# A change to a kernel

A Trainium2 kernel in raw Bass. Each change is traced through the code before it is run; then its result is given, and at the end why.

## The inputs

From the reference program:

~~~python
D_MODEL = 2048
BATCH = 1
SEQ = 512
DEPTH = 1
S5_WIDTH = D_MODEL // 4
S5_GROUP = 16
S5_GROUPS = S5_WIDTH // S5_GROUP
S5_STATE = 64
S5_DT_MIN = 1e-3
S5_DT_MAX = 1e-1
POOL_WIDTH = D_MODEL // 4
POOL_WINDOWS = (2, 4, 8, 16)
POOL_NGROUPS = len(POOL_WINDOWS)
POOL_GROUP = POOL_WIDTH // POOL_NGROUPS
GLA_HEADS = 4
GLA_V_WIDTH = D_MODEL // 2
GLA_K_WIDTH = GLA_V_WIDTH // 2
GLA_DK = GLA_K_WIDTH // GLA_HEADS
GLA_DV = GLA_V_WIDTH // GLA_HEADS
GLA_GATE_RANK = 16
GLA_TAU = 16.0
GLA_CHUNK = 64
MIX_WIDTH = S5_WIDTH + POOL_WIDTH + GLA_V_WIDTH
IN_SPLITS = (S5_WIDTH, POOL_WIDTH, GLA_K_WIDTH, GLA_K_WIDTH, GLA_V_WIDTH, GLA_GATE_RANK, GLA_V_WIDTH)
IN_WIDTH = sum(IN_SPLITS)
D_FF = 5632
CONV_WIDTH = 3
PLE_DIM = 256
EPS = 1e-6
kernel_name = "hymba_s5_pool_gla_hybrid"
~~~

The reference program's inputs, by name, type and shape:

~~~text
x: float32 [1, 512, 2048]
p: float32 [1, 1, 512, 256]
norm_mix_w: float32 [1, 2048]
w_in: float32 [1, 2048, 4112]
s5_a_re: float32 [1, 32, 64]
s5_a_im: float32 [1, 32, 64]
s5_log_dt: float32 [1, 32]
s5_b_re: float32 [1, 32, 64, 16]
s5_b_im: float32 [1, 32, 64, 16]
s5_c_re: float32 [1, 32, 16, 64]
s5_c_im: float32 [1, 32, 16, 64]
s5_d: float32 [1, 512]
s5_w_glu: float32 [1, 512, 512]
s5_b_glu: float32 [1, 512]
pool_w: float32 [1, 4, 128, 128]
pool_scale: float32 [1, 512]
gla_w_a2: float32 [1, 16, 512]
gla_b_a: float32 [1, 512]
gla_norm_w: float32 [1, 256]
w_out: float32 [1, 2048, 2048]
norm_ffn_w: float32 [1, 2048]
w_up: float32 [1, 2048, 11264]
conv_w: float32 [1, 3, 5632]
conv_b: float32 [1, 5632]
w_down: float32 [1, 5632, 2048]
norm_ple_w: float32 [1, 2048]
w_ple: float32 [1, 256, 2048]
w_pg: float32 [1, 2048, 2048]
final_norm_w: float32 [2048]
~~~

## The kernel

This version passes the check below. Parts that the changes do not touch are left out, as marked.

~~~python
from contextlib import ExitStack, contextmanager
import math
import concourse.bass as bass
from concourse import mybir
P = 128
SEQ = 512
D = 2048
KT = D // P
D_FF = 5632
FT = D_FF // P
QUARTERS = 4
QT = FT // QUARTERS
# ... lines 13 to 46 left out
FAST = FT - STD_PAIRS
PRODUCTS = 7
# ... lines 49 to 51 left out
HALF_K = KT // 2
RING = 4
BLOCK = HALF_K * P
A11, S3, S2, S1, A12, A22, S4 = range(PRODUCTS)
# ... lines 56 to 58 left out
GATES = KT // 2
# ... lines 60 to 115 left out
def build(nc, A):
    with ExitStack() as ctx:
        def sb(name, shape, dt=F32, where=ctx):
            return where.enter_context(nc.sbuf_tensor(name, shape, dt))
        def sem(name):
            return ctx.enter_context(nc.semaphore(name))
# ... lines 122 to 125 left out
        fast_x = ExitStack()
        xb = {b: sb(f"x_block{b}", [P, HALF_K, 2, HALF_T], F32R, fast_x) for b in (S1, A12, A22, S4)}
        fast_x.close()
        down_x = ExitStack()
        mid_b = [sb(f"mid_b_{h}", [P, QT, SEQ], F32R, down_x) for h in ("hi", "lo")]
        mid_raw = sb("mid_raw", [P, 2 * MID_SLOTS, SEQ], where=down_x)
        down_x.close()
        gate_x = ExitStack()
        gb = {b: sb(f"gate_block{b}", [P, HALF_K, 2, HALF_T], F32R, gate_x) for b in (A12, A22, S4, S1)}
        gate_x.close()
        ple_x = ExitStack()
        sb("ple_edge", [P, 16 * SEQ], where=ple_x)
        ple_stage = sb("ple_stage", [P, PLE_SLOTS, SEQ], where=ple_x)
        p_hi = sb("p_hi", [P, PLE_KT, SEQ], F32R, ple_x)
        sb("ple_edge_b", [P, 6 * SEQ], where=ple_x)
        p_raw = sb("p_raw", [P, PLE_KT, SEQ], where=ple_x)
        ple_x.close()
# ... lines 143 to 145 left out
        w_hi = [sb(f"w_hi{s}", [P, D], F32R) for s in range(2)]
        w_lo = [sb(f"w_lo{s}", [P, D], F32R) for s in range(2)]
        Y = sb("Y", [P, KT, SEQ])
# ... lines 149 to 155 left out
        mix = ExitStack()
        QKV = sb("QKV", [P, KT, SEQ], where=mix)
        causal = sb("causal_sb", [P, P], U32, mix)
        low_rank = sb("low_rank", [COPIES * 2 * RANK, SEQ], where=mix)
# ... lines 160 to 162 left out
        s5 = ExitStack()
        Q = [sb(f"Q{s}", [P, 2, PER_BATCH, STEPS + 1, 32], where=s5) for s in range(2)]
        intra = sb("intra", [P, PER_BATCH, P], where=s5)
        drive = [sb(f"drive{z}", [P, PER_BATCH, P], where=s5) for z in range(2)]
        y_blocks = sb("y_blocks", [P, PER_BATCH, BLOCKS], where=s5)
        s5s = sb("s5s", [P, 20, PAIRS], where=s5)
        powers = sb("powers", [P, 2, PAIRS, STEPS + 1], where=s5)
        back = sb("back", [P, 2, PAIRS, STEPS], where=s5)
        s5.close()
        gla = ExitStack()
        log_a = sb("log_a", [P, SEQ], where=gla)
        e_buf = sb("e_buf", [P, SEQ], where=gla)
        k_dec = sb("k_dec", [P, SEQ], where=gla)
        k_tok = sb("k_tok", [P, 4, P], where=gla)
        sc = sb("sc", [P, 4, P], where=gla)
        k_cross = sb("k_cross", [P, SPANS, CHUNK], where=gla)
        S = sb("S", [P, SPANS - 1, DV], where=gla)
        decay = sb("decay", [P, CHUNKS], where=gla)
        corr = sb("corr_sb", [P, POOL_TILES, 16], where=gla)
        span_decay = sb("span_decay", [P, SPANS], where=gla)
        gla.close()
        mix.close()
        outp = ExitStack()
        x_res = sb("x_res", [P, KT, SEQ], where=outp)
        outp.close()
        gate_s = ExitStack()
        for b in (A11, S3, S2):
            gb[b] = sb(f"gate_block{b}", [P, HALF_K, 2, HALF_T], F32R, gate_s)
        gate_s.close()
        fast_s = ExitStack()
        sb("edge_s", [P, 72], where=fast_s)
        for b in (S3, S2, A11):
            xb[b] = sb(f"x_block{b}", [P, HALF_K, 2, HALF_T], F32R, fast_s)
        fast_s.close()
        fast_t = ExitStack()
        sb("edge_t", [P, 72], where=fast_t)
        sb("x_block_S3_place", [P, 2 * HALF_K, HALF_T], where=fast_t)
        t3 = sb("t3", [P, HALF_K, HALF_T], where=fast_t)
        fast_t.close()
        mid_a = [sb(f"mid_a_{h}", [P, QT, SEQ], F32R) for h in ("hi", "lo")]
        sq = sb("sq", [P, SEQ])
        ss = sb("ss", [P, SEQ])
        sb("edge_p", [P, P])
        parts_p = ExitStack()
        sb("p_edge", [P, 2 * SEQ], where=parts_p)
        p_lo = sb("p_lo", [P, PLE_KT, SEQ], F32R, parts_p)
        parts_p.close()
        conv_acc = sb("conv_acc", [P, SEQ])
        silu_g = sb("silu_g", [P, SEQ])
        val = sb("val", [P, SEQ])
# ... lines 213 to 228 left out
        first_k, second_k = slice(0, HALF_K), slice(HALF_K, KT)
# ... lines 230 to 232 left out
        x_of = {S3: T3, S2: T2, A11: B11, S1: T1, A12: B21, A22: T4, S4: B22}
# ... lines 234 to 276 left out
        lo_made = sem("lo_made")
# ... lines 278 to 362 left out
        s3_made = sem("s3_made")
        s1_in, S1_FROM = y_in[2:4], 16 * PER_BATCH
        s1_made = sem("s1_made")
        s_made = sem("s_made")
        blk_hi = sem("blk_hi")
        blk_lo = sem("blk_lo")
# ... lines 369 to 399 left out
        gb_hi, GB_HI = xb_hi_made, PRODUCTS
        gb_lo, GB_LO = xb_lo_made, PRODUCTS
        h_back, H_BACK = s5_in, 80
        raw_in, RAW_IN = {A11: x_in[0], S3: x_in[1], A12: x_in[2], A22: x_in[3]}, 16
        g_sums, G_SUMS = s_made, 2 * FAST + 1
# ... lines 405 to 424 left out
        def num(i, each, at):
            return at if i is None else each * i + at
        def ring(tensors, c, b, rows=False):
            slot = (PRODUCTS * c + b) % RING
            block = tensors[(1, 0)[slot // 2]][:, slot % 2 * BLOCK:(slot % 2 + 1) * BLOCK]
            return block.rearrange("p (k t) -> p k t", t=HALF_T) if rows and b == S1 and c else block
        def raw_block(c, b):
# ... lines 432 to 440 stand in the diff
        def sums_made(c, b):
            return {S2: 2 * c + min(c, 1) + 1, S1: 2, S4: 2 * c + 3}[b]
        def place(c, b, part=0, width=1):
            at = {A11: 0, A12: 0, S2: 1, S1: 2, S4: 2, S3: 3, A22: 3}[b]
            return bank[(4, 0)[c % 2] + at][:, part * HALF_T:(part + width) * HALF_T]
        def mid_chunk(m):
# ... lines 447 to 449 left out
        def mid_from(q, t):
            if q == 0:
                return Y[:, HALF_K + t if t < HALF_K else t - 3, :]
# ... lines 453 to 469 left out
        def _(sp):
# ... lines 471 to 492 left out
            for n in range(IN_TILES):
# ... lines 494 to 506 left out
                src = A["w_in_g"] if n == N_G else A["w_in"][n - (n > N_G)]
                if n == 0:
                    sp.dma_start(params[:], A["params"]).then_inc(params_in, 16)
                    for g in range(len(X_GROUPS) - 1):
                        gs = slice(X_GROUPS[g], X_GROUPS[g + 1])
                        sp.dma_start(Y[:, gs, :], A["x"][:, gs, :]).then_inc(x_in[g], 16)
# ... lines 513 to 518 left out
                if n == 1:
                    sp.dma_start(ident[:], A["ident"]).then_inc(s5_in, 16)
                    sp.dma_start(iota_t, A["iota"][:, 0:BLOCKS]).then_inc(s5_in, 16)
                    for c in range(2):
                        sp.dma_start(B_in[c], A["s5_b"][:, c, :]).then_inc(s5_in, 16)
                    sp.dma_start(CM.rearrange("p z (i r) -> p z i r", r=32), A["s5_c"]).then_inc(s5_in, 16)
                    sp.dma_start(causal[:], A["causal"]).then_inc(a2_in, 16)
                    sp.dma_start(w_a2[:], A["w_a2"]).then_inc(a2_in, 16)
                if n == HEAD_SLOT + 2:
                    sp.wait_ge(y_added, S5_TILES)
                    sp.dma_start(Y[:, 12:16, :], A["w_glu"]).then_inc(glu_in, 16)
                    sp.dma_start(corr[:], A["corr"]).then_inc(a2_in, 16)
                if n == HEAD_SLOT + 5:
                    sp.wait_ge(glu_done, 4)
                    sp.dma_start(w_pool, A["w_pool"]).then_inc(wpool_in, 16)
# ... lines 534 to 536 left out
            sp.dma_start(x_res[:, 0:2, :], A["x"][:, 0:2, :]).then_inc(xres_in[0], 16)
# ... lines 538 to 541 left out
            for i in range(1, KT // 2):
# ... lines 543 to 545 left out
                sp.dma_start(x_res[:, two, :], A["x"][:, two, :]).then_inc(xres_in[i % 2], 16)
                keep_h(i - 1)
            for s in range(2):
                weights(STD0 + s, 0, A["w_up"][s], W_FULL)
            keep_h(KT // 2 - 1)
            for n in range(2, 2 * STD_PAIRS):
                weights(STD0 + n, 0, A["w_up"][n], W_FULL)
            def up_in_raw(i, c):
                src = [A["w_up"][num(i, 2 * FAST_UNROLL, 2 * (c + STD_PAIRS) + z)] for z in range(2)]
                if i is not None or c >= 2:
                    sp.wait_ge(blk_lo, num(i, FAST_UNROLL * PRODUCTS, PRODUCTS * (c - 1)))
                for z in range(2):
                    sp.dma_start(up_raw[c % 2][z], src[z]).then_inc(up_in[c % 2], 16)
                if i is not None or c:
                    if i is None and c == 1:
                        sp.wait_ge(xb_lo_made, A12 + 2)
                    sp.dma_start(s1_raw[c % 2], src[1][:, 0:BLOCK].rearrange("p (k t) -> p k t", t=HALF_T)).then_inc(s1_in[c % 2], 16)
# ... lines 563 to 572 left out
            sp.wait_ge(xb_lo_made, PRODUCTS)
            sp.wait_ge(mid_out, 16 * QT)
            sp.wait_ge(blk_lo, PRODUCTS * (FAST - 1))
            sp.dma_start(Y[:, 8:12, :], mid_dram[0:4].rearrange("t p n -> p t n")).then_inc(first_mid_in[0], 16)
            for s in range(2):
                weights(DOWN0 + s, 0, A["w_down"][s], W_DOWN, free=False)
            sp.wait_ge(blk_lo, PRODUCTS * (FAST - 1) + S1 + 1)
            sp.dma_start(Y[:, 12:16, :], mid_dram[4:8].rearrange("t p n -> p t n")).then_inc(first_mid_in[1], 16)
            sp.wait_ge(blk_lo, PRODUCTS * FAST)
            sp.dma_start(Y[:, 5:HALF_K, :], mid_dram[HALF_K:QT].rearrange("t p n -> p t n")).then_inc(first_mid_in[2], 16)
            sp.dma_start(Y[:, 0:5, :], h_dram[:, 0:5, :]).then_inc(h_in[0], 16)
            def rest_of_h():
                sp.wait_ge(mid_lo_made, QT)
                sp.dma_start(Y[:, 5:HALF_K, :], h_dram[:, 5:HALF_K, :]).then_inc(h_in[1], 16)
                sp.dma_start(Y[:, HALF_K:KT, :], h_dram[:, HALF_K:KT, :]).then_inc(h_in[2], 16)
            def mid_in_raw(m):
                first, n, at = mid_chunk(m)
                if m < MID_SLOTS:
                    sp.wait_ge(product_done, PRODUCTS * FAST)
# ... lines 592 to 603 left out
            for q in range(QUARTERS):
                for i in range(KT // 2):
                    if q < QUARTERS - 1 and i < MID_CHUNKS:
                        mid_in_raw(MID_CHUNKS * q + i)
                    for s in range(2):
                        j = KT * q + 2 * i + s
                        if j >= 2:
                            weights(DOWN0 + j, 0, A["w_down"][j], W_DOWN)
                    if q == 0 and i == 1:
                        rest_of_h()
                    if q == QUARTERS - 1 and i == 0:
                        sp.wait_ge(mid_out, 16 * FT)
                        sp.wait_ge(mid_lo_made, FT)
                        sp.dma_start(p_raw[:], A["p"]).then_inc(p_landed, 16)
                    if q == QUARTERS - 1 and i >= 2:
                        park_h(i - 2)
            for s in range(2):
                weights(PLE0 + s, 0, A["w_ple"][s], W_FULL)
            park_h(KT // 2 - 2)
            park_h(KT // 2 - 1)
            def gate_raw_in(c, b):
                if c == 0:
                    sp.wait_ge(lo_made, PLE0 + (1 if b in (S3, A22) else 2))
# ... lines 627 to 637 stand in the diff
                c = n // 2
                sp.dma_start(ple_in_use[:], ple_dram[:, 2 * c + 1 - n % 2, :]).then_inc(ple_landed, 16)
            for b in (S3, A22, A11, A12):
                gate_raw_in(0, b)
            for j in range(KT):
                sp.wait_ge(ple_out, j + 1)
                sp.dma_start(ple_dram[:, j, :], ple_stage[:, j % PLE_SLOTS, :]).then_inc(ple_sent[j % PLE_SLOTS][0], 16)
            ple_all_sent(sp)
# ... lines 646 to 664 stand in the diff
                sp.wait_ge(out_made, e + 1)
                sp.dma_start(A["out"][:, POOL_OUT, in_half(e)], Y[:, POOL_OUT, in_half(e)]).then_inc(written, 16)
            for j in OUT_ORDER:
                sp.wait_ge(*((out_pool_made, j + 1) if j < POOL_OUT else (out_made, (j + 2 if j < KT - 2 else 2 * KT - 1 - j) - POOL_OUT)))
                sp.dma_start(A["out"][:, j, :], Y[:, j, :]).then_inc(written, 16)
            sp.wait_ge(written, 16 * (KT + 1))
        @block.tensor
        def _(pe):
# ... lines 673 to 676 left out
            def rank_tile(slot, out):
                for k in range(KT):
                    w = w_hi[slot][:, COPIES * 2 * k * RANK:COPIES * 2 * (k + 1) * RANK]
# ... lines 680 to 682 left out
            def tile(slot, out, x_h, x_l, kts, before=None, front=False):
                for k in range(kts):
# ... lines 685 to 687 left out
                    last = product(out, w_hi[slot][:, ks], w_lo[slot][:, ks], x_h[:, k, :], x_l[:, k, :],
# ... lines 689 to 692 left out
            def value_tile(half, s, slot):
                for j in range(SPANS):
# ... lines 695 to 697 left out
                    for kk in range(KT // V_SLOTS):
                        k, ws = V_SLOTS * s + kk, slice(kk * SEQ, (kk + 1) * SEQ)
                        last = product(bank[V_BANKS[half][j]][:], xs_hi[:, k, js], xs_lo[:, k, js], w_hi[slot][:, ws],
                                       w_lo[slot][:, ws], k == 0, k == KT - 1, onto=True)
# ... lines 702 to 939 left out
            def fast_pair(i, c, first=False):
                for b in range(PRODUCTS):
                    pe.wait_ge(blk_lo, num(i, FAST_UNROLL * PRODUCTS, PRODUCTS * c + b + 1))
# ... lines 943 to 998 left out
            def gate_pair(c):
                for b in range(PRODUCTS):
                    pe.wait_ge(blk_lo, gate_index(c, b) + 1)
                    if c == 0:
                        pe.wait_ge(gb_lo, GB_LO + 4 * HALF_K + (LATE.index(b) + 1 if b in LATE else 0))
# ... lines 1004 to 1029 left out
            pe.wait_ge(value_sq, VALUE_SQ + GATES)
# ... lines 1031 to 1036 left out
            for j in range(4):
                if j % 2 == 0:
                    pe.wait_ge(gate_sq, GATE_SQ + GATES + j // 2)
# ... lines 1040 to 1051 left out
        def _(act):
# ... lines 1053 to 1055 left out
            def w_half(c, e=0, width=W_FULL, used=0):
                landed(act, c, e)
                act.wait_ge(tile_done, 2 * e + (c - 1 - used))
                nc.scalar.activation(w_hi[c % 2][:, 0:width], w_raw[c % 2][:, 0:width], ACT.Copy).then_inc(hi_made, 1)
            def w_half_halves(n):
                landed(act, n)
                for half in range(2):
                    hs = slice(half * D // 2, (half + 1) * D // 2)
                    nc.scalar.activation(w_hi[n][:, hs], w_raw[n][:, hs],
                                         ACT.Copy).then_inc((hi_begun, hi_made)[half], 1)
            def w_half_rank():
# ... lines 1067 to 1071 left out
                nc.scalar.activation(w[:, :, :, 0, :], raw, ACT.Copy).then_inc(hi_made, 1)
            def w_first(c):
                landed(act, c)
                nc.scalar.activation(w_hi[c % 2][:], w_raw[c % 2][:], ACT.Copy).then_inc(hi_made, 1)
# ... lines 1076 to 1112 left out
            def keep_y(c):
# ... lines 1114 to 1116 left out
                nc.scalar.activation(y_blocks[:], bank[7][:].rearrange("p (i n) -> p i n", i=PER_BATCH),
                                     ACT.Copy).then_inc(y_blocks_made, 1)
# ... lines 1119 to 1145 left out
            def head_tokens(h):
                act.wait_ge(k_turned, h + 1)
                nc.scalar.activation(k_tok[:], bank[2][:].rearrange("p (j d) -> p j d", j=4),
                                     ACT.Copy).then_inc(k_tok_made, 1)
# ... lines 1150 to 1169 left out
            def split_a2():
                act.wait_ge(a2_in, 32)
                nc.scalar.activation(w_a2_parts[:], w_a2[:], ACT.Copy).then_inc(rank_hi, 1)
            def split_g():
                act.wait_ge(evacuated, N_G + 1)
                nc.scalar.activation(g_parts[:], g_lr[:], ACT.Copy).then_inc(rank_hi, 1)
# ... lines 1176 to 1203 left out
            nc.scalar.activation(rstd[:], bank[7][:], ACT.Copy).then_inc(rstd_made, 1)
# ... lines 1205 to 1280 left out
            nc.scalar.activation(rstd[:], bank[2][:], ACT.Copy).then_inc(rstd_made, 1)
            def mid_half(q, t):
                if q == 0:
                    act.wait_ge(first_mid_in[t // 4], FIRST_MID[t // 4])
                    act.wait_ge(product_done, PRODUCTS * (FAST - 1) + S2 + 1)
                else:
                    m = MID_CHUNKS * (q - 1) + t // 2
                    act.wait_ge(mid_in[m % MID_SLOTS], 16 * (m // MID_SLOTS + 1))
                    if q == 1:
                        act.wait_ge(product_done, PRODUCTS * FAST)
                    else:
                        act.wait_ge(tile_done, DOWN0 + KT * (q - 1))
                nc.scalar.activation(mids[q % 2][0][:, t, :], mid_from(q, t), ACT.Copy).then_inc(mid_hi_made, 1)
# ... lines 1294 to 1303 left out
            def x_block_half(b, made, n):
                act.wait_ge(made, n)
                nc.scalar.activation(xb[b][:, :, 0, :], x_of[b], ACT.Copy).then_inc(xb_hi_made, 1)
            def block_half(i, c, b):
# ... lines 1308 to 1310 left out
                if b == S3:
                    act.wait_ge(*((s3_made, num(i, 16 * FAST_UNROLL, 16 * c)) if c else (first_s3_made, 1)))
# ... lines 1313 to 1318 left out
                nc.scalar.activation(ring(w_hi, c, b, True), raw_block(c, b), ACT.Copy).then_inc(blk_hi, 1)
            def keep_m1(i, c):
                act.wait_ge(product_done, num(i, FAST_UNROLL * PRODUCTS, PRODUCTS * c + A11 + 1))
                if i is not None or c:
                    act.wait_ge(u2_made, num(i, FAST_UNROLL, c))
                nc.scalar.activation(m_one, place(c, A11, 0, 2), ACT.Copy).then_inc(m1_kept, 1)
            def take_c11(i, c):
                act.wait_ge(product_done, num(i, FAST_UNROLL * PRODUCTS, PRODUCTS * c + A12 + 1))
                act.wait_ge(conv_made, num(i, FAST_UNROLL, c + STD_PAIRS))
                nc.scalar.activation(c11, place(c, A12), ACT.Copy).then_inc(m1_kept, 1)
            def fast_pair(i, c, first=False, last=False):
                block_half(i, c, S1)
                if first:
                    x_block_half(A12, x_normed, KT)
                else:
                    first_tap(i, c - 1)
                block_half(i, c, A12)
                if not first:
                    silu(i, c + STD_PAIRS - 1)
                if first:
                    x_block_half(S4, x_normed, KT)
                block_half(i, c, A22)
                keep_m1(i, c)
                block_half(i, c, S4)
# ... lines 1343 to 1345 left out
                else:
                    block_half(i, c + 1, A11)
                    block_half(i, c + 1, S3)
                take_c11(i, c)
                if not last:
                    block_half(i, c + 1, S2)
            for f in range(STD_PAIRS):
                if f < STD_PAIRS - 1:
                    w_half(STD0 + 2 * f + 2)
                if f == 1:
                    x_block_half(S3, x_summed, 1)
                    x_block_half(A11, x_normed, KT)
                if f == 2:
                    x_block_half(S2, x_summed, 3)
# ... lines 1360 to 1363 left out
            block_half(None, 0, A11)
            block_half(None, 0, S3)
            act.wait_ge(front_read, KT // 2 + 1)
            x_block_half(S1, x_summed, 2)
            x_block_half(A22, x_summed, 4)
            act.wait_ge(tile_done, DOWN0)
            block_half(None, 0, S2)
# ... lines 1371 to 1377 left out
            act.wait_ge(product_done, PRODUCTS * FAST - 2)
# ... lines 1379 to 1381 left out
            act.wait_ge(product_done, PRODUCTS * FAST)
# ... lines 1383 to 1387 left out
            def scale_h(i):
                act.wait_ge(h_kept, 16 * (KT + 2 * i + 2))
                for k in (i, i + HALF_K):
                    nc.scalar.activation(Y[:, k, :], Y[:, k, :], ACT.Identity, scale=par("ple", k)).then_inc(h_scaled, 1)
                act.wait_ge(h_scaled, H_SCALED + 2 * i + 2)
                nc.scalar.activation(gb[A11][:, i, 0, :], Y[:, i, first_t], ACT.Copy).then_inc(gb_hi, 1)
            def first_sums_half(i):
                act.wait_ge(t_made, T_MADE + 4 * i + 2)
                nc.scalar.activation(gb[S1][:, i, 0, :], sum_a, ACT.Copy).then_inc(gb_hi, 1)
                nc.scalar.activation(gb[S3][:, i, 0, :], sum_b, ACT.Copy).then_inc(gb_hi, 1)
            def second_sum_half(i):
                act.wait_ge(t_made, T_MADE + 4 * i + 3)
                nc.scalar.activation(gb[S2][:, i, 0, :], sum_a, ACT.Copy).then_inc(gb_hi, 1)
            def ple_copy(j):
                if j >= PLE_SLOTS:
                    ple_row_sent(act, j - PLE_SLOTS)
                act.wait_ge(ple_done, j + 1)
                nc.scalar.activation(ple_stage[:, j % PLE_SLOTS, :], bank[3 + j % 4][:], ACT.Copy).then_inc(ple_out, 1)
            def late_half(b, src):
                act.wait_ge(t_made, T_MADE + 4 * HALF_K)
                act.wait_ge(h_scaled, H_SCALED + KT)
                if b == S4:
# ... lines 1410 to 1426 stand in the diff
                    if last_q and j == 2:
                        act.wait_ge(p_landed, P_LANDED + 16)
                        act.wait_ge(mid_lo_made, FT)
                        for k in range(PLE_KT):
                            nc.scalar.activation(p_hi[:, k, :], p_raw[:, k, :], ACT.Copy).then_inc(p_hi_made, 1)
                    c = KT * q + j + DOWN0 + 2
                    w_half(c, width=W_DOWN if c < DOWN_END else W_FULL)
# ... lines 1434 to 1456 left out
            late_half(A12, B21)
            ple_copy(6)
            ple_copy(7)
            gate_half(0, A11)
# ... lines 1461 to 1464 left out
            late_half(A22, T4)
            for j in range(11, KT):
                ple_copy(j)
            gate_half(0, S2)
            gate_half(0, S1)
            root(2, norm4[:, 1, :], norm4[:, 0, :])
            late_half(S4, B22)
# ... lines 1472 to 1484 left out
            for c in range(GATES):
                if c:
                    gate_half(c, S1)
                gate_half(c, A12)
# ... lines 1489 to 1491 left out
                gate_half(c, A22)
                if c:
                    gate_square(c, c_gate, 2 * c - 2, h_made, gate_sq)
                if c == 0:
                    act.wait_ge(rstd_spread, 3)
                    nc.scalar.activation(rstd[:], bank[2][:], ACT.Copy).then_inc(rstd_made, 1)
                gate_half(c, S4)
                if c >= 2:
                    scale_pair(c - 2)
                if c < GATES - 1:
                    gate_half(c + 1, A11)
                    gate_half(c + 1, S3)
                    gate_half(c + 1, S2)
                else:
                    scale_pair(c - 1)
                    gate_sigmoid(GATES, c_gate, gate_ready, gate_made, in_half(0))
# ... lines 1508 to 1511 left out
            act.wait_ge(value_sq, VALUE_SQ + GATES)
# ... lines 1513 to 1515 left out
            act.wait_ge(gate_sq, GATE_SQ + GATES + 1)
            scale_out(KT - 2)
            act.wait_ge(rstd_spread, 5)
            nc.scalar.activation(rstd[:], bank[7][:], ACT.Copy).then_inc(rstd_made, 1)
        @block.vector
        def _(dve):
# ... lines 1522 to 1875 left out
            def block_rest(i, c, b):
                g = num(i, FAST_UNROLL * PRODUCTS, PRODUCTS * c + b)
                dve.wait_ge(blk_hi, g + 1)
                tt(ring(w_lo, c, b, True), raw_block(c, b), ring(w_hi, c, b, True).bitcast(F32), ALU.subtract).then_inc(blk_lo, 1)
            def first_s3():
                dve.wait_ge(up_in[0], 32)
                tt(raw_block(0, S3), raw_block(0, S3), raw_block(0, A11), ALU.add).then_inc(first_s3_made, 1)
            def sum_s2(i, c):
                dve.wait_ge(blk_lo, num(i, FAST_UNROLL * PRODUCTS, PRODUCTS * c + S3 + 1))
                tt(raw_block(c, S2), raw_block(c, A22), raw_block(c, S2), ALU.add).then_inc(s_made, 1)
            def first_s1():
                dve.wait_ge(s_made, 1)
                dve.wait_ge(blk_lo, A11 + 1)
                tt(raw_block(0, S1), raw_block(0, S2), raw_block(0, S1), ALU.subtract).then_inc(s_made, 1)
            def sum_s4(i, c):
                dve.wait_ge(s_made, num(i, 2 * FAST_UNROLL, sums_made(c, S2)))
                dve.wait_ge(blk_lo, num(i, FAST_UNROLL * PRODUCTS, PRODUCTS * c + A12 + 1))
                tt(raw_block(c, S4), raw_block(c, S4), raw_block(c, S2), ALU.add).then_inc(s_made, 1)
            def join_m(i, c):
                dve.wait_ge(m1_kept, num(i, 2 * FAST_UNROLL, 2 * c + 1))
                dve.wait_ge(product_done, num(i, FAST_UNROLL * PRODUCTS, PRODUCTS * c + S2 + 1))
# ... lines 1897 to 1903 left out
            def take_c22(i, c):
                dve.wait_ge(product_done, num(i, FAST_UNROLL * PRODUCTS, PRODUCTS * c + S1 + 1))
# ... lines 1906 to 1908 left out
                tt(c22, c22, place(c, S1, 1), ALU.subtract).then_inc(c22_made, 1)
            def begin_c21(i, c):
                dve.wait_ge(product_done, num(i, FAST_UNROLL * PRODUCTS, PRODUCTS * c + A22 + 1))
                return links.inc(tt(c21, u2, place(c, A22), ALU.subtract))
            def end_c21(i, c, begun):
                dve.wait_ge(v_link, begun)
                tt(c21, c21, place(c, A22, 1), ALU.subtract).then_inc(c21_made, 1)
            def take_c11(i, c):
                dve.wait_ge(m1_kept, num(i, 2 * FAST_UNROLL, 2 * c + 2))
                tt(c11, c11, place(c, A12, 1), ALU.add).then_inc(c11_made, 1)
            def take_c12(i, c):
                dve.wait_ge(product_done, num(i, FAST_UNROLL * PRODUCTS, PRODUCTS * c + S4 + 1))
                link(tt(c12, place(c, S4), u2, ALU.subtract))
                tt(c12, c12, place(c, S4, 1), ALU.add).then_inc(c12_made, 1)
# ... lines 1923 to 2012 left out
            def add_down(q, j):
# ... lines 2014 to 2019 left out
                if q == 0 and j == HALF_K:
# ... lines 2021 to 2030 left out
            def gate_block_rest(b, i, src, n):
                dve.wait_ge(gb_hi, GB_HI + n)
                tt(gb[b][:, i, 1, :], src, gb[b][:, i, 0, :].bitcast(F32), ALU.subtract).then_inc(gb_lo, 1)
            def first_sums(i):
                dve.wait_ge(h_scaled, H_SCALED + 2 * i + 2)
                t_sum(sum_a, Y[:, i, first_t], Y[:, i, second_t])
                t_sum(sum_b, Y[:, i + HALF_K, second_t], Y[:, i, second_t])
            def first_rests(i):
                gate_block_rest(A11, i, Y[:, i, first_t], 4 * i + 1)
                dve.wait_ge(t_made, T_MADE + 4 * i + 2)
                gate_block_rest(S1, i, sum_a, 4 * i + 2)
                gate_block_rest(S3, i, sum_b, 4 * i + 3)
                dve.wait_ge(gb_lo, GB_LO + 4 * i + 2)
                t_sum(sum_a, Y[:, i + HALF_K, second_t], sum_a, ALU.add)
            def second_rest(i):
                dve.wait_ge(t_made, T_MADE + 4 * i + 3)
                gate_block_rest(S2, i, sum_a, 4 * i + 4)
                t_sum(Y[:, i, first_t], sum_a, Y[:, i + HALF_K, first_t])
                dve.wait_ge(gb_lo, GB_LO + 4 * i + 4)
# ... lines 2050 to 2070 left out
            second_rest(6)
            first_sums(7)
            first_rests(7)
            second_rest(7)
            def late_rest(b, src):
                n = 4 * HALF_K + LATE.index(b) + 1
                dve.wait_ge(gb_hi, GB_HI + n)
# ... lines 2078 to 2094 stand in the diff
                tt(c12, place(FAST + c, S4), gu2, ALU.subtract).then_inc(c12_made, 1)
                dve.wait_ge(c12_made, FAST + c + 1)
                tt(c12, c12, rstd[:, in_half(1)], ALU.mult).then_inc(gate_ready, 1)
            def gate_u(c):
                dve.wait_ge(product_done, gate_index(c, S2) + 1)
                sp2 = place(FAST + c, S2)
                link(nc.vector.tensor_copy(gu2, place(FAST + c, A11)))
# ... lines 2102 to 2105 left out
            def gate_c22(c):
                dve.wait_ge(product_done, gate_index(c, S1) + 1)
                if c:
                    dve.wait_ge(ss_added, SS_ADDED + 16 * (2 * c - 1))
                tt(c_value[:, in_half(1)], gu3, place(FAST + c, S1), ALU.subtract).then_inc(c22_made, 1)
            def gate_c11(c):
                dve.wait_ge(product_done, gate_index(c, A12) + 1)
                if c:
                    dve.wait_ge(ss_added, SS_ADDED + 32 * c)
                ins = tt(c_gate[:, in_half(0)], place(FAST + c, A12), rstd[:, in_half(0)], ALU.mult)
                if c == GATES - 1:
                    ins.then_inc(gate_ready, 1)
            def gate_c21(c):
                dve.wait_ge(product_done, gate_index(c, A22) + 1)
                tt(c_value[:, in_half(0)], gu2, place(FAST + c, A22), ALU.subtract).then_inc(c21_made, 1)
                dve.wait_ge(c22_made, FAST + c + 1)
                dve.wait_ge(c21_made, FAST + c + 1)
                tt(c_value, c_value, rstd[:], ALU.mult).then_inc(value_ready, 1)
            def finish_value(c):
                dve.wait_ge(value_sig, VALUE_SIG + c + 1)
# ... lines 2126 to 2147 stand in the diff
            late_rest(A22, T4)
            gate_rest(0, S2)
            gate_rest(0, S1)
            dve.wait_ge(ple_done, KT)
# ... lines 2152 to 2157 stand in the diff
                    gate_rest(c, S1)
# ... lines 2159 to 2165 stand in the diff
                    dve.wait_ge(rstd_made, 3)
                gate_rest(c, S4)
# ... lines 2168 to 2179 stand in the diff
            gate_c12(GATES - 1)
            finish_last(1)
            dve.wait_ge(sum_spread, 4)
            v, y, t = norm4[:, 0, :], norm4[:, 1, :], norm4[:, 2, :]
            ts(v, bank[5][:, 0:4], 1.0 / D, EPS, ALU.mult, ALU.add).then_inc(var_made, 1)
            dve.wait_ge(root_made, 4)
            link(newton(y, v, t))
# ... lines 2187 to 2197 left out
        def _(pool):
# ... lines 2199 to 2356 left out
            def add_in(i, c):
                gate, value = [A["w_up"][num(i, 2 * FAST_UNROLL, 2 * (c + STD_PAIRS) + z)] for z in range(2)]
                pool.wait_ge(up_in[c % 2], num(i, 32 * (FAST_UNROLL // 2), 32 * (c // 2 + 1)))
                if c > 1:
                    pool.wait_ge(s3_made, num(i, 16 * FAST_UNROLL, 16 * (c - 1)))
                pool.dma_start(raw_block(c, S3), gate[:, 0:BLOCK], accum_op=ALU.add).then_inc(s3_made, 16)
                if c:
# ... lines 2364 to 2366 left out
                    pool.dma_start(raw_block(c, S1), value[:, BLOCK:].rearrange("p (k t) -> p k t", t=HALF_T), accum_op=ALU.add).then_inc(s1_made, 16)
            for f in range(STD_PAIRS):
                keep_mid(None, f)
            add_in(None, 1)
            with pool.Fori(0, FAST_LOOPS) as i:
                for c in range(1, 1 + FAST_UNROLL):
                    add_in(i, c + 1)
                    keep_mid(i, c + STD_PAIRS - 1)
            for c in range(1 + FAST_LOOPS * FAST_UNROLL, FAST):
                if c < FAST - 1:
# ... lines 2377 to 2386 stand in the diff
                    pool.wait_ge(ss_added, SS_ADDED + 16 * n)
                if n == 0:
# ... lines 2389 to 2401 stand in the diff
                tt(Y[:, j, :], Y[:, j, :], rstd[:], ALU.mult).then_inc(out_pool_made, 1)
INPUTS = ["x", "p", "params", "ident", "corr", "iota", "causal", "s5_b", "s5_c", "w_in", "w_in_g", "w_a2", "w_glu",
          "w_pool", "w_out", "w_up", "w_down", "w_ple", "w_pg"]
def lay_out(x, p, norm_mix_w, w_in, s5_a_re, s5_a_im, s5_log_dt, s5_b_re, s5_b_im, s5_c_re, s5_c_im, s5_d,
            s5_w_glu, s5_b_glu, pool_w, pool_scale, gla_w_a2, gla_b_a, gla_norm_w, w_out, norm_ffn_w, w_up,
            conv_w, conv_b, w_down, norm_ple_w, w_ple, w_pg, final_norm_w):
    import numpy as np
# ... lines 2409 to 2427 left out
    out["w_pg"] = tiles(w_pg[0])
# ... lines 2429 to 2456 left out
def kernel(**inputs):
# ... lines 2458 to 2462 left out
    A = {n: nc.dram_tensor(f"in_{n}", arrays[n].shape, mybir.dt.from_np(arrays[n].dtype), kind="ExternalInput").ap()
         for n in INPUTS}
    A["out"] = nc.dram_tensor("out_h", (P, KT, SEQ), F32, kind="ExternalOutput").ap()
    build(nc, A)
# ... lines 2467 to 2469 left out
~~~

## The check

Each version is built for the chip and then run in the instruction-level simulator with its race detector on. The run must end, and the outputs must be finite and agree with the reference within bounds. A version can fail by a data race, a semaphore race, a deadlock, NaN or inf, wrong values, a read of memory that it has not written, or a refusal by the build. The simulator fills memory that was never written with NaN and refuses most reads of bytes that still belong to an earlier tile.

## Change 1, to the kernel above

~~~diff
--- before.py
+++ after.py
@@ -432,9 +432,10 @@
             gate, value = up_raw[c % 2]
             return {S3: value[:, 0:BLOCK], S2: value[:, 0:BLOCK], A11: gate[:, 0:BLOCK], S1: gate[:, 0:BLOCK] if c == 0 else s1_raw[c % 2],
                     A12: gate[:, BLOCK:], A22: value[:, BLOCK:], S4: gate[:, BLOCK:]}[b]
-        def gate_raw(b):
+        def gate_raw(c, b):
             upper, lower = w_raw[0], w_raw[1]
-            return {A11: upper[:, 0:BLOCK], S1: upper[:, 0:BLOCK], A12: upper[:, BLOCK:], S4: upper[:, BLOCK:],
+            s4_place = Y[:, KT - 2:KT, :].rearrange("p k t -> p (k t)") if c < GATES - 1 else lower[:, 0:BLOCK]
+            return {A11: upper[:, 0:BLOCK], S1: upper[:, 0:BLOCK], A12: upper[:, BLOCK:], S4: s4_place,
                     S3: lower[:, 0:BLOCK], S2: lower[:, 0:BLOCK], A22: lower[:, BLOCK:]}[b]
         def gate_index(c, b):
             return PRODUCTS * (FAST + c) + b
@@ -627,11 +628,11 @@
                 elif b == A11:
                     sp.wait_ge(blk_lo, gate_index(c - 1, S1) + 1)
                 elif b == S3:
-                    sp.wait_ge(g_sums, G_SUMS + 3 * c)
+                    sp.wait_ge(g_sums, G_SUMS + 4 * c)
                 else:
-                    sp.wait_ge(blk_lo, gate_index(c - 1, {A22: A22, A12: S4}[b]) + 1)
+                    sp.wait_ge(blk_lo, gate_index(c - 1, b) + 1)
                 part = slice(BLOCK, 2 * BLOCK) if b in (A12, A22) else slice(0, BLOCK)
-                sp.dma_start(gate_raw(b), A["w_pg"][2 * c + (b in (S3, A22))][:, part]).then_inc(raw_in[b], 16)
+                sp.dma_start(gate_raw(c, b), A["w_pg"][2 * c + (b in (S3, A22))][:, part]).then_inc(raw_in[b], 16)
             def ple_row_in(n):
                 if n:
                     sp.wait_ge(ple_used, n)
@@ -646,19 +647,24 @@
             sp.wait_ge(sq_used, 3 * KT)
             ple_row_in(0)
             sp.wait_ge(gb_lo, GB_LO + PRODUCTS * HALF_K - 3 * (HALF_K - 1))
-            for c in range(GATES):
+            def h_rows_in(c):
                 two = slice(2 * c, 2 * c + 2)
+                if c == GATES - 1:
+                    sp.wait_ge(blk_lo, gate_index(c - 1, S4) + 1)
                 sp.dma_start(Y[:, two, :], h_dram[:, two, :]).then_inc(h_back, 16)
+            h_rows_in(0)
             for c in range(GATES):
                 if c:
                     ple_row_in(2 * c - 1)
                 if c < GATES - 1:
+                    gate_raw_in(c + 1, S3)
                     gate_raw_in(c + 1, A11)
+                    gate_raw_in(c + 1, A12)
                 if c:
                     ple_row_in(2 * c)
+                    h_rows_in(c)
                 if c < GATES - 1:
-                    for b in (S3, A22, A12):
-                        gate_raw_in(c + 1, b)
+                    gate_raw_in(c + 1, A22)
             sp.wait_ge(blk_lo, gate_index(GATES - 1, S1) + 1)
             sp.dma_start(w_raw[0][:, 0:SEQ], ple_dram[:, KT - 2, :]).then_inc(last_ple, 16)
             for e in range(2):
@@ -1410,17 +1416,15 @@
                     ple_all_sent(act)
                 nc.scalar.activation(gb[b][:, :, 0, :], src, ACT.Copy).then_inc(gb_hi, 1)
             def gate_half(c, b):
-                if b in raw_in and b != S3:
+                if b in (A11, A12, A22):
                     act.wait_ge(raw_in[b], RAW_IN + 16 * (c + 1))
-                if b == S3:
-                    act.wait_ge(s3_made, 16 * (FAST + c))
-                if b in (S2, S1, S4):
-                    act.wait_ge(g_sums, G_SUMS + 3 * c + {S2: 1, S1: 2, S4: 3}[b])
+                if b in (S3, S2, S1, S4):
+                    act.wait_ge(g_sums, G_SUMS + 4 * c + {S3: 1, S2: 2, S1: 3, S4: 4}[b])
                 if c == 0 and b < RING:
                     act.wait_ge(ple_done, KT if b >= 2 else PLE_PER)
                 else:
                     act.wait_ge(product_done, gate_index(c, b) - (RING - 1))
-                nc.scalar.activation(ring(w_hi, FAST + c, b), gate_raw(b), ACT.Copy).then_inc(blk_hi, 1)
+                nc.scalar.activation(ring(w_hi, FAST + c, b), gate_raw(c, b), ACT.Copy).then_inc(blk_hi, 1)
             for q in range(QUARTERS):
                 for j in range(KT):
                     last_q = q == QUARTERS - 1
@@ -2078,17 +2082,23 @@
                 tt(gb[b][:, :, 1, :], src, gb[b][:, :, 0, :].bitcast(F32), ALU.subtract).then_inc(gb_lo, 1)
             def gate_rest(c, b):
                 dve.wait_ge(blk_hi, gate_index(c, b) + 1)
-                tt(ring(w_lo, FAST + c, b), gate_raw(b), ring(w_hi, FAST + c, b).bitcast(F32), ALU.subtract).then_inc(blk_lo, 1)
+                tt(ring(w_lo, FAST + c, b), gate_raw(c, b), ring(w_hi, FAST + c, b).bitcast(F32), ALU.subtract).then_inc(blk_lo, 1)
+            def gate_s3(c):
+                dve.wait_ge(raw_in[A11], RAW_IN + 16 * (c + 1))
+                dve.wait_ge(raw_in[S3], RAW_IN + 16 * (c + 1))
+                tt(gate_raw(c, S3), gate_raw(c, A11), gate_raw(c, S3), ALU.add).then_inc(g_sums, 1)
             def gate_sums(c):
                 dve.wait_ge(raw_in[A22], RAW_IN + 16 * (c + 1))
                 dve.wait_ge(blk_lo, gate_index(c, S3) + 1)
-                tt(gate_raw(S2), gate_raw(A22), gate_raw(S2), ALU.add).then_inc(g_sums, 1)
-                dve.wait_ge(g_sums, G_SUMS + 3 * c + 1)
-                tt(gate_raw(S1), gate_raw(S2), gate_raw(S1), ALU.subtract).then_inc(g_sums, 1)
+                tt(gate_raw(c, S2), gate_raw(c, A22), gate_raw(c, S2), ALU.add).then_inc(g_sums, 1)
+                dve.wait_ge(g_sums, G_SUMS + 4 * c + 2)
+                dve.wait_ge(blk_lo, gate_index(c, A11) + 1)
+                tt(gate_raw(c, S1), gate_raw(c, S2), gate_raw(c, S1), ALU.subtract).then_inc(g_sums, 1)
             def gate_s4(c):
-                dve.wait_ge(blk_lo, gate_index(c, A12) + 1)
-                dve.wait_ge(g_sums, G_SUMS + 3 * c + 2)
-                tt(gate_raw(S4), gate_raw(S4), gate_raw(S2), ALU.add).then_inc(g_sums, 1)
+                dve.wait_ge(raw_in[A12], RAW_IN + 16 * (c + 1))
+                dve.wait_ge(g_sums, G_SUMS + 4 * c + 3)
+                dve.wait_ge(blk_lo, gate_index(c, S2) + 1)
+                tt(gate_raw(c, S4), gate_raw(c, A12), gate_raw(c, S2), ALU.add).then_inc(g_sums, 1)
             def gate_c12(c):
                 dve.wait_ge(product_done, gate_index(c, S4) + 1)
                 c12 = c_gate[:, in_half(1)]
@@ -2126,22 +2136,23 @@
                 dve.wait_ge(ple_landed, PLE_LANDED + 16 * (2 * c + 1))
                 tt(c_value, c_value, ple_in_use[:], ALU.mult).then_inc(ple_used, 1)
                 dve.wait_ge(ple_used, 2 * c + 1)
-                dve.wait_ge(h_back, H_BACK + 16 * GATES)
+                dve.wait_ge(h_back, H_BACK + 16 * (c + 1))
                 tt(Y[:, 2 * c + 1, :], Y[:, 2 * c + 1, :], c_value, ALU.add).then_inc(value_h, 1)
             def finish_gate(c):
                 dve.wait_ge(gate_made, c + 1)
                 dve.wait_ge(ple_landed, PLE_LANDED + 16 * (2 * c + 2))
                 tt(c_gate, c_gate, ple_in_use[:], ALU.mult).then_inc(ple_used, 1)
                 dve.wait_ge(ple_used, 2 * c + 2)
-                dve.wait_ge(h_back, H_BACK + 16 * GATES)
                 tt(Y[:, 2 * c, :], Y[:, 2 * c, :], c_gate, ALU.add).then_inc(h_made, 1)
             def finish_last(e):
                 part, y = c_gate[:, in_half(e)], Y[:, KT - 2, in_half(e)]
                 dve.wait_ge(gate_made, GATES + e)
                 dve.wait_ge(last_ple, LAST_PLE + 16)
                 link(tt(part, part, w_raw[0][:, in_half(e)], ALU.mult))
+                dve.wait_ge(h_back, H_BACK + 16 * GATES)
                 tt(y, y, part, ALU.add).then_inc(h_made, 1)
             late_rest(A12, B21)
+            gate_s3(0)
             gate_rest(0, A11)
             gate_rest(0, S3)
             gate_sums(0)
@@ -2152,6 +2163,8 @@
             dve.wait_ge(sum_spread, 3)
             rms_small(bank[2], 1.0 / D, var_made, root_made, diag_made, 3, c_value)
             late_rest(S4, B22)
+            dve.wait_ge(gb_lo, GB_LO + PRODUCTS * HALF_K - 3 * (HALF_K - 1))
+            gate_s4(0)
             for c in range(GATES):
                 if c:
                     gate_c12(c - 1)
@@ -2159,7 +2172,6 @@
                 gate_rest(c, A12)
                 if c:
                     finish_gate(c - 1)
-                gate_s4(c)
                 gate_rest(c, A22)
                 gate_u(c)
                 if c == 0:
@@ -2168,12 +2180,14 @@
                 gate_c22(c)
                 if c < GATES - 1:
                     gate_rest(c + 1, A11)
+                    gate_s3(c + 1)
                     gate_rest(c + 1, S3)
                     gate_sums(c + 1)
                 gate_c11(c)
                 gate_c21(c)
                 if c < GATES - 1:
                     gate_rest(c + 1, S2)
+                    gate_s4(c + 1)
                 else:
                     finish_last(0)
                 finish_value(c)
@@ -2377,10 +2391,6 @@
                     add_in(None, c + 1)
                 keep_mid(None, c + STD_PAIRS - 1)
             keep_mid(None, FT - 1)
-            def gate_add_in(c):
-                pool.wait_ge(raw_in[S3], RAW_IN + 16 * (c + 1))
-                pool.wait_ge(s3_made, 16 * (FAST + c - 1))
-                pool.dma_start(gate_raw(S3), A["w_pg"][2 * c][:, 0:BLOCK], accum_op=ALU.add).then_inc(s3_made, 16)
             def add_squares(n, done, c_tile):
                 pool.wait_ge(done, HEADS + n // 2 + 1)
                 if n:
@@ -2389,13 +2399,9 @@
                     pool.dma_start(h_ss[:], c_tile).then_inc(ss_added, 16)
                 else:
                     pool.dma_start(h_ss[:], c_tile, accum_op=ALU.add).then_inc(ss_added, 16)
-            gate_add_in(0)
-            gate_add_in(1)
             for c in range(GATES - 1):
                 add_squares(2 * c, value_sq, c_value)
                 add_squares(2 * c + 1, gate_sq, c_gate)
-                if c + 2 < GATES:
-                    gate_add_in(c + 2)
             pool.wait_ge(scaled, POOL_OUT)
             pool.wait_ge(rstd_made, 4)
             for j in range(POOL_OUT):
~~~

### Trace

1. Hunks in order.
- `gate_raw(c, b)`: S4 moves from `upper[:, BLOCK:]` to `Y[:, 14:16, :]` for c < 7 and `lower[:, 0:BLOCK]` for c = 7.
- `gate_raw_in`: S3 waits for `G_SUMS + 4 * c`; A12 and A22 wait for their own `blk_lo`.
- SP loop: h rows come in pairs through `h_rows_in(c)`; load order is S3, A11, A12, A22.
- ACT `gate_half`: S3 waits on `g_sums`, four counts per pair.
- DVE: new `gate_s3`; changed `gate_sums` and `gate_s4`.
- DVE finishes: `h_back` thresholds become `16 * (c + 1)`; the wait leaves `finish_gate` and moves inside `finish_last`.
- DVE order: `gate_s3(0)`, `gate_s4(0)` before the loop, `gate_s4(c + 1)` after `gate_rest(c + 1, S2)`.
- Pool: `gate_add_in` and its calls go.

2. Shapes. BLOCK = 8 * 128 = 1024 and `Y[:, 14:16, :]` holds 2 * 512 = 1024 adjacent fp32, so the rearrange merges to [P, 1024]. All three operands of each sum are SBUF fp32 at full partitions, so they start in one quadrant. No allocation is added. Legal on DVE.

3. Value of S3. Before: `w_pg[2c+1]` first part plus `w_pg[2c]` first part by DMA accumulate. Now: `tt(gate_raw(c, S3), gate_raw(c, A11), gate_raw(c, S3), ALU.add)`, and A11 is loaded from `w_pg[2c][:, 0:BLOCK]`. Same sum, provided A11 is still raw. S1 overwrites it only in `gate_sums(c)`, issued later and behind `blk_lo` A11 + 1. Both source loads are waited for. Closed.

4. `g_sums` counts. The base 2*FAST+1 is S2 and S4 per fast pair plus `first_s1`. DVE order is s3(0), S2(0), S1(0), s4(0), then in iteration c: s3(c+1), S2, S1, s4(c+1). For c = 0 the values are +1..+4; c = 3: +13..+16; c = 7: +29..+32. The ACT table {S3: 1, S2: 2, S1: 3, S4: 4} matches, as do `4 * c + 2` before S1 and `4 * c + 3` before S4.

5. `blk_lo` order: the rests run S1, A12, A22, S4 in iteration c, then A11, S3, S2 of c + 1. That is index order, so each threshold still names its block.

6. Are the raw buffers free when reloaded?
- S3(c+1) writes `lower[:, 0:BLOCK]` after g_sums +4(c+1), i.e. S4(c) done. S4 itself waited for `blk_lo` S2(c) + 1 and for the S1 sum, so every reader of S2 is past.
- A11(c+1) waits for the S1(c) rest, the last reader of that half.
- A12(c+1) waits for the A12(c) rest. The second reader, `gate_s4(c)`, is covered because SP has already waited for g_sums +4(c+1) for S3.
- A22(c+1) waits for the A22(c) rest; the S2 sum read it before S4(c), again covered.
ACT's reads precede each rest through `blk_hi`.

7. S4's new place. Could `gate_s4(0)` overwrite h rows 14 and 15 still needed? Before it stands `dve.wait_ge(gb_lo, GB_LO + PRODUCTS * HALF_K - 3 * (HALF_K - 1))`, above the base GB_LO 56 - 21 = 35 = 4*8 + 3, all split blocks including the late ones. ACT's late halves read Y before those rests, by `gb_hi`. Is the company of SP's `sq_used` wait needed? `late_half` waits for all `h_scaled`, and `scale_h` rewrites Y in place after `h_kept`, so parking reads are past; DVE also waited for `sum_spread` 3, after the statistics. Closed.

8. Reuse of that place: `gate_s4(c+1)` writes after waiting for `blk_lo` S2(c+1) + 1, greater than S4(c) + 1, so both readers of S4(c) are done. For c = 7 the output is in place over S2(7): its S1 reader is waited for by +3 and its rest by `blk_lo`. `Y[:, 14:16]` is then free for h: `h_rows_in(7)` waits for `blk_lo` of (6, S4) + 1. `gate_s4(7)` does not touch Y. Closed. The other pairs, rows 0 to 13, do not overlap the place.

9. `h_back` thresholds. The Trainium skill's DMA page warns that two DMAs in flight on one semaphore can satisfy an intermediate count together. Can h pair c + 1 be in flight while DVE waits for 80 + 16(c+1)? `h_rows_in(c + 1)` follows `ple_row_in(2c + 2)`, which waits for `ple_used` ≥ 2c + 2. That count comes from `finish_gate(c)`, issued on DVE after `finish_value(c)` passed its `h_back` wait. For c = 0: pair 1 is issued after `ple_used` 2, after the wait for 96. For c = 6: pair 7 follows `ple_used` 14, after the wait for 192. Only one is ever in flight. The base 80 is five earlier loads (ident, iota, two of B_in, CM).

10. `finish_gate(c)` without a wait: rows 2c and 2c + 1 arrive in one DMA, and `finish_value(c)` on the same engine already waited for it. `finish_last(0)` precedes `finish_value(7)` and has its own wait for 16 * GATES, before the first read of row 14. Closed.

11. `raw_in` as a semaphore race: each next load follows a rest or sum that follows every wait on the former count. For A12, `gate_s4(c)` and `gate_half(c, A12)` both pass before the A12(c) rest; for A11 and S3, `gate_s3(c)` and ACT's A11 wait pass before the S1 rest and the S4 sum. A22's two waiters likewise precede the A22 rest.

12. Deadlock, start. SP loads all four raw parts of pair 0 behind `lo_made` only. ACT issues `late_half(A12)` before `gate_half(0, A11)`, so DVE passes `late_rest(A12)`, performs `gate_s3(0)`, and frees S3. `gate_s4(0)` needs rest S2(0), already issued. SP in c = 0 then gets S3(1), A11(1), A12(1); A22(1) follows the A22(0) rest, and DVE reaches `gate_sums(1)` only afterwards.

13. Deadlock, middle c = 3. SP: `ple_row_in(5)` needs `finish_value(2)`, end of DVE iteration 2; S3(4) needs `gate_s4(3)`, also in iteration 2; A11(4) and A12(4) need S1(3), A12(3) rests, early in iteration 3; `ple_row_in(6)` needs `finish_gate(2)`, right after the A12 rest and fed by row 5; then h pair 3 and A22(4) after rest A22(3). DVE needs S3(4), A22(4), A12(4) and h pair 3 only later in iteration 3. ACT's wait for `gate_s3(4)` comes after its A11(4) half, which lets DVE past `gate_rest(4, A11)`. No cycle.

14. Deadlock, last. Iteration 7 on SP: row 13 after `finish_value(6)`, row 14 after `finish_gate(6)`, h pair 7, then `last_ple` after the S1(7) rest. DVE `finish_last(0)` needs both, and neither waits on it. `last_ple` writes `w_raw[0][:, 0:SEQ]`, disjoint from A12 in the upper half and S4 in `lower`.

15. Pool removal: its waits were on `raw_in[S3]` and `s3_made`. `add_squares(0)` waits for `value_sq`, a much later event, and keeps its `ss_added` chain, so h_ss is no less protected. No printed gate line still waits for the extra `s3_made` counts; omitted lines cannot be judged.

16. Weighing: no fault found. The riskiest new access is S4 in Y rows 14 and 15, closed at entry by the `gb_lo` wait at GB_LO + 35 and at exit by `sp.wait_ge(blk_lo, gate_index(c - 1, S4) + 1)`. The partial `h_back` counts are closed by `ple_used`. The forecast is a pass.

Verdict before the run: it passes the check (chance of passing: 90 in 100).

### Result

The version passed the check.

## Why change 1 passed

A near version failed with a data race:

~~~text
RaceCondition: Single-core race (core 0)
READ(w_raw0) without proper synchronization with prior op WRITE(w_raw0) that updates x_in0 to 32, but this READ only waited on x_in0 >= 16. The prior op is SDMA packets on HWDGE queue of SP (qSPDynamicHW) engines 0,1,2,3,4,5,6,7,8,9,10,11,12,13,14,15 (#369 on engine 0).
Prior Instruction I-623 :  SP DMACopy wait:S[lo_made]>=123 out=[dt.float32@w_raw0_set:[[2048, 128], [1, 1024]]] in=[dt.float32@in_w_pg_set:[[2048, 128], [1, 1024]]] queue=qSPDynamicHW mode=Copy oob_is_err=True cce_op=AluOpType.bypass single_packet=False ant_dge_precooked=True  update:S[x_in0]+=16
[cut]
~~~

From that version to this one (the hunks that bear on the fault; 7 others are left out):

~~~diff
--- before.py
+++ after.py
@@ -2083,20 +2083,21 @@
             def gate_rest(c, b):
                 dve.wait_ge(blk_hi, gate_index(c, b) + 1)
-                tt(ring(w_lo, FAST + c, b), gate_raw(b), ring(w_hi, FAST + c, b).bitcast(F32), ALU.subtract).then_inc(blk_lo, 1)
+                tt(ring(w_lo, FAST + c, b), gate_raw(c, b), ring(w_hi, FAST + c, b).bitcast(F32), ALU.subtract).then_inc(blk_lo, 1)
             def gate_s3(c):
-                dve.wait_ge(raw_in[A11], 16 * (c + 1))
+                dve.wait_ge(raw_in[A11], RAW_IN + 16 * (c + 1))
                 dve.wait_ge(raw_in[S3], RAW_IN + 16 * (c + 1))
-                tt(gate_raw(S3), gate_raw(A11), gate_raw(S3), ALU.add).then_inc(g_sums, 1)
+                tt(gate_raw(c, S3), gate_raw(c, A11), gate_raw(c, S3), ALU.add).then_inc(g_sums, 1)
             def gate_sums(c):
                 dve.wait_ge(raw_in[A22], RAW_IN + 16 * (c + 1))
                 dve.wait_ge(blk_lo, gate_index(c, S3) + 1)
-                tt(gate_raw(S2), gate_raw(A22), gate_raw(S2), ALU.add).then_inc(g_sums, 1)
+                tt(gate_raw(c, S2), gate_raw(c, A22), gate_raw(c, S2), ALU.add).then_inc(g_sums, 1)
                 dve.wait_ge(g_sums, G_SUMS + 4 * c + 2)
                 dve.wait_ge(blk_lo, gate_index(c, A11) + 1)
-                tt(gate_raw(S1), gate_raw(S2), gate_raw(S1), ALU.subtract).then_inc(g_sums, 1)
+                tt(gate_raw(c, S1), gate_raw(c, S2), gate_raw(c, S1), ALU.subtract).then_inc(g_sums, 1)
             def gate_s4(c):
-                dve.wait_ge(raw_in[A12], 16 * (c + 1))
-                dve.wait_ge(g_sums, G_SUMS + 4 * c + 2)
-                tt(gate_raw(S4), gate_raw(A12), gate_raw(S2), ALU.add).then_inc(g_sums, 1)
+                dve.wait_ge(raw_in[A12], RAW_IN + 16 * (c + 1))
+                dve.wait_ge(g_sums, G_SUMS + 4 * c + 3)
+                dve.wait_ge(blk_lo, gate_index(c, S2) + 1)
+                tt(gate_raw(c, S4), gate_raw(c, A12), gate_raw(c, S2), ALU.add).then_inc(g_sums, 1)
             def gate_c12(c):
                 dve.wait_ge(product_done, gate_index(c, S4) + 1)
~~~

`gate_s3(0)` could most easily have broken here. It is a new DVE read of `gate_raw(c, A11)` on a reused semaphore. `raw_in` maps A11 to `x_in[0]`, which the first load of `x` already raised to 16, hence `RAW_IN = 16`. The passing line `dve.wait_ge(raw_in[A11], RAW_IN + 16 * (c + 1))` asks for 32 at c = 0, so the `w_pg` load must have landed. The near version had `dve.wait_ge(raw_in[A11], 16 * (c + 1))`, which is 16 and was met by the old load. Its message says exactly that: the write takes `x_in0` to 32, the read waited for 16. The reader is not named; it is likely `gate_s3(0)`. `gate_s4` lacked the same base on `raw_in[A12]`; no message covers that. The deciding rule, that a reused semaphore's threshold must include its earlier counts, comes from the code and the message. The DMA page adds that only the full increment means the data has landed.

The new S4 place in `Y` rests on the `gb_lo` wait at GB_LO + 35 before `gate_s4(0)`, and on SP's `blk_lo` wait for S4 of pair 6 before h rows 14 and 15 return. The version without those waits was not run.

On a chip. No chip run of this version is shown, and a pass in the simulator leaves that open.

The trace in hindsight. The forecast was right. Recounted: 56 - 21 = 35, `g_sums` +29 to +32 at c = 7, `h_back` 96 and 192 on base 80. Steps 6 to 9 carried the verdict on buffer reuse and h rows. The base count of `raw_in` was never tested: step 3 says only "Both source loads are waited for", and step 11 treats reloads between pairs, not the 16 left by the `x` load. Step 7 leans on left-out lines for the statistics reads and the contents of `LATE`, step 15 on left-out gate lines. The pass settles those doubts for the simulator.

To carry over. When a new DVE sum replaces an accumulating DMA and waits on a load semaphore that earlier loads have already raised, compute its first threshold with that base and check that the old count alone cannot meet it.
